# A change to a kernel

A Trainium2 kernel in Tile. Each change is traced through the code before it is run; then its result is given, and at the end why.

## The inputs

From the reference program:

~~~python
D_MODEL = 1024
BATCH = 1
SEQ = 4096
DEPTH = 2
DEC_BATCH = 8
DEC_SEQ = 16
PAST_LEN = 2048
CHUNK = 64
N_A_LAYERS = DEPTH // 2
N_B_LAYERS = DEPTH - N_A_LAYERS
D_RNN = D_MODEL
N_RG_BLOCKS = 4
RG_BLOCK = D_RNN // N_RG_BLOCKS
CONV_WIDTH = 4
RG_C = 8.0
N_HEADS = 16
HEAD_DIM = 64
N_KV_HEADS = 2
GROUP = N_HEADS // N_KV_HEADS
WINDOW = 128
WIN_CHUNKS = WINDOW // CHUNK
EPS = 1e-6
kernel_name = "yoco_rglru_swa_sink_stream_step"
_drawn_inputs = setup_inputs
def setup_inputs(seed: int = 0) -> dict:
    key = jax.random.key(seed)
    ks = iter(jax.random.split(key, 32))
    nrm = lambda shape, scale: jax.random.normal(next(ks), shape, jnp.float32) * scale
    f32 = jnp.float32
    kv_len = min(WINDOW, PAST_LEN)
    u = jax.random.uniform(next(ks), (N_A_LAYERS, D_RNN), f32, 0.9, 0.999)
    a_base = u ** (1.0 / RG_C)
    a_lambda = jnp.log(a_base) - jnp.log1p(-a_base)
    return {
        "x_prompt": nrm((BATCH, SEQ, D_MODEL), 1.0),
        "x_sample": nrm((DEC_BATCH, DEC_SEQ, D_MODEL), 1.0),
        "cache_k": nrm((DEC_BATCH, kv_len, N_KV_HEADS, HEAD_DIM), 1.0),
        "cache_v": nrm((DEC_BATCH, kv_len, N_KV_HEADS, HEAD_DIM), 1.0),
        "state_conv": nrm((N_A_LAYERS, DEC_BATCH, CONV_WIDTH - 1, D_RNN), 1.0),
        "state_rglru": nrm((N_A_LAYERS, DEC_BATCH, D_RNN), 0.5),
        "a_norm": 1.0 + nrm((N_A_LAYERS, D_MODEL), 0.02),
        "a_w_in": nrm((N_A_LAYERS, D_MODEL, 2 * D_RNN), D_MODEL ** -0.5),
        "a_conv_w": nrm((N_A_LAYERS, CONV_WIDTH, D_RNN), CONV_WIDTH ** -0.5),
        "a_conv_b": nrm((N_A_LAYERS, D_RNN), 0.02),
        "a_gate_a_w": nrm((N_A_LAYERS, N_RG_BLOCKS, RG_BLOCK, RG_BLOCK), RG_BLOCK ** -0.5),
        "a_gate_a_b": nrm((N_A_LAYERS, D_RNN), 0.02),
        "a_gate_x_w": nrm((N_A_LAYERS, N_RG_BLOCKS, RG_BLOCK, RG_BLOCK), RG_BLOCK ** -0.5),
        "a_gate_x_b": nrm((N_A_LAYERS, D_RNN), 0.02),
        "a_lambda": a_lambda,
        "a_w_out": nrm((N_A_LAYERS, D_RNN, D_MODEL), D_RNN ** -0.5),
        "kv_norm": 1.0 + nrm((D_MODEL,), 0.02),
        "w_kv": nrm((D_MODEL, 2 * N_KV_HEADS * HEAD_DIM), D_MODEL ** -0.5),
        "k_norm": 1.0 + nrm((HEAD_DIM,), 0.02),
        "b_norm": 1.0 + nrm((N_B_LAYERS, D_MODEL), 0.02),
        "b_w_in": nrm((N_B_LAYERS, D_MODEL, 2 * N_HEADS * HEAD_DIM), D_MODEL ** -0.5),
        "q_norm": 1.0 + nrm((N_B_LAYERS, HEAD_DIM), 0.02),
        "sinks": nrm((N_B_LAYERS, N_HEADS), 0.5),
        "b_w_out": nrm((N_B_LAYERS, N_HEADS * HEAD_DIM, D_MODEL), (N_HEADS * HEAD_DIM) ** -0.5),
    }
def setup_inputs(seed=0):
    import zlib
    import numpy as np
    out = dict(_drawn_inputs(seed))
    spreads = {}
    factors = {'a_norm': 2.806,
     'a_gate_a_b': 8.0,
     'a_gate_x_b': 7.769,
     'kv_norm': 2.813,
     'k_norm': 2.894,
     'b_norm': 8.0,
     'q_norm': 8.0,
     'sinks': 34.256}
    for name, (base, spread) in spreads.items():
        noise = np.random.default_rng([zlib.crc32(name.encode()), seed]).standard_normal(out[name].shape)
        drawn = base * np.exp(spread * noise) if base else spread * noise
        out[name] = __import__('jax').numpy.asarray(drawn.astype(out[name].dtype))
    for name, factor in factors.items():
        out[name] = (out[name] * factor).astype(out[name].dtype)
    return out
~~~

## The kernel

This version passes the check below. Parts that the changes do not touch are left out, as marked.

~~~python
# ... lines 1 to 4 stand in the diff
from concourse.masks import make_identity
from concourse._compat import with_exitstack
F16 = mybir.dt.float16
BF16 = mybir.dt.bfloat16
F32 = mybir.dt.float32
U32 = mybir.dt.uint32
I32 = mybir.dt.int32
AF = mybir.ActivationFunctionType
OP = mybir.AluOpType
AX = mybir.AxisListType.X
PSUM = bass.MemoryType.PSUM
DRAM = bass.MemoryType.DRAM
P = 128
KT = 8
NB = 256
NS = 128
EPS = 1e-6
XS = 64.0
V_AN, V_CW, V_CB, V_BA, V_BX, V_LAM, V_KN, V_BN, V_QN = 0, 1, 5, 6, 7, 8, 9, 10, 11
OGS = 2.0 ** -39 * (1 - 2.0 ** -9)
PASSES = ((0, 0), (0, 1), (1, 0))
class Env:
    def col(self):
        self.ncol = getattr(self, "ncol", 0) + 1
        return self.cols[:, self.ncol - 1:self.ncol]
def after(e, i):
    return e.tc.issue_after(getattr(i, "ins", i))
def bc(ap, n):
    return ap.unsqueeze(2).to_broadcast([ap.shape[0], ap.shape[1], n])
def pow2_floor(e, m, div, lo, tag):
    nc = e.nc
    p = e.sm.tile(list(m.shape), F32, name="p2" + tag)
    nc.vector.tensor_scalar(p, m, 1.0 / div, lo, op0=OP.mult, op1=OP.max)
    nc.vector.tensor_scalar(p.bitcast(U32), p.bitcast(U32), 0x7F800000, None, op0=OP.bitwise_and)
    return p
def rsqrt(e, v, scale, eps, tag):
    nc = e.nc
    w = list(v.shape)
    x = e.sm.tile(w, F32, name="rx" + tag)
    y = e.sm.tile(w, F32, name="ry" + tag)
    t = e.sm.tile(w, F32, name="rt" + tag)
    if isinstance(eps, float):
        nc.vector.tensor_scalar(x, v, scale, eps, op0=OP.mult, op1=OP.add)
    else:
        nc.vector.scalar_tensor_tensor(x, v, scale, eps, op0=OP.mult, op1=OP.add)
    nc.vector.tensor_scalar(t.bitcast(U32), x.bitcast(U32), 1, None, op0=OP.logical_shift_right)
    nc.vector.tensor_scalar(y.bitcast(I32), t.bitcast(I32), -1.0, float(0x5F3759DF), op0=OP.mult, op1=OP.add)
    nc.vector.tensor_scalar(x, x, -0.5, None, op0=OP.mult)
    for _ in range(3):
        nc.vector.tensor_tensor(t, y, y, op=OP.mult)
# ... lines 55 to 57 left out
def absmax_rows(e, mx, fac, tag):
    m1 = e.sm.tile([P, 1], F32, name="m1" + tag)
    e.nc.vector.tensor_tensor_reduce(mx, mx, fac, scale=1.0, scalar=2.0 ** -100, op0=OP.mult, op1=OP.max, accum_out=m1)
# ... lines 61 to 63 left out
    ps = e.ps_s.tile([P, 512], F32, name=e.t_pss)[:, :P]
    nc.tensor.matmul(ps, m1.to_broadcast([P, P]), e.ident, start=True, stop=True)
    m2 = e.sm.tile([P, 1], F32, name="m2" + tag)
    nc.vector.tensor_reduce(m2, ps, axis=AX, op=OP.max)
# ... lines 68 to 75 left out
class Prep:
# ... lines 77 to 91 left out
    def largest(self, pieces):
        e = self.e
        for i, (k, c0, c1) in enumerate(self.ranges):
# ... lines 95 to 100 left out
    def rest(self, ends):
        if isinstance(ends, list):
            for k, t in enumerate(ends):
# ... lines 104 to 115 left out
    def finish(self):
# ... lines 117 to 125 left out
        for i, (k, c0, c1) in enumerate(self.ranges[self.pool:], self.pool):
            r = self.raw[k][:, c0:c1]
            nc.gpsimd.tensor_tensor(r, r, gs[:, i:i + 1].to_broadcast([P, c1 - c0]), op=OP.mult)
        for i, (k, c0, c1) in enumerate(self.ranges):
            f, r = w[:, k].bitcast(F16), self.raw[k][:, c0:c1]
            hi, lo = f[:, c0:c1], f[:, wid + c0:wid + c1]
            if i < self.pool:
                nc.scalar.activation(hi, r, AF.Copy, scale=gs[:, i:i + 1])
                self.ready = nc.vector.scalar_tensor_tensor(lo, r, gs[:, i:i + 1], hi, op0=OP.mult, op1=OP.subtract)
            else:
                nc.scalar.activation(hi, r, AF.Copy)
                nc.gpsimd.tensor_tensor(lo, r, hi, op=OP.subtract)
        return s_, si
def part(w, k, a, c0, c1):
    n = w.shape[-1]
    return w[:, k].bitcast(F16)[:, a * n + c0:a * n + c1]
def prep_slot(e, slot, src, fac, facabs, ends, wid=512, pool=6, act=()):
    w = e.wp.tile([P, KT, wid], F32, name=f"w{slot}")
    p = Prep(e, w, src, [(k, 0, wid) for k in range(KT)], ends, pool, act)
    return p.factors(fac, facabs) if ends is not None else p
def rstd_of(e, a, b, out):
    nc = e.nc
    w = list(out.shape)
    x, y, t = (e.sm.tile(w, F32, name=f"r{c}n{w[1]}", bufs=2 if w[1] < 4 else 1) for c in "xyt")
    if b is None:
        nc.vector.tensor_scalar(x, a, 1024 * EPS, None, op0=OP.add)
    else:
        nc.vector.scalar_tensor_tensor(x, a, 1024 * EPS, b, op0=OP.add, op1=OP.add)
    nc.vector.tensor_scalar(t.bitcast(U32), x.bitcast(U32), 1, None, op0=OP.logical_shift_right)
    nc.vector.tensor_scalar(y.bitcast(I32), t.bitcast(I32), -1.0, float(0x5F3759DF + (11 << 23)), op0=OP.mult, op1=OP.add)
    nc.vector.tensor_scalar(x, x, -0.5 * 2.0 ** -22, None, op0=OP.mult)
    for i in range(3):
        nc.vector.tensor_tensor(t, y, y, op=OP.mult)
        nc.vector.tensor_tensor(t, t, x, op=OP.mult)
        last = nc.vector.scalar_tensor_tensor(out if i == 2 else y, t, 1.5, y, op0=OP.add, op1=OP.mult)
    return last
def pair_rows(e, x, r, hi, lo):
    e.nc.scalar.activation(hi, x, AF.Copy, scale=r)
    e.nc.vector.scalar_tensor_tensor(lo, x, r, hi, op0=OP.mult, op1=OP.subtract)
def squares(e, x, out):
    junk = e.tmp.tile([P, 512], BF16, name="junk", bufs=1)
    e.nc.scalar.activation(junk, x, AF.Square, accum_out=out)
def mm3(e, ps, w, x, ks, every=None):
    nc = e.nc
    for i, k in enumerate(ks):
        for j, (a, b) in enumerate(PASSES):
            nc.tensor.matmul(ps, w(k, a), x(k, b), start=(i == 0 and j == 0), stop=(i == len(ks) - 1 and j == 2))
        if (i + 1) % (every or (2 if ps.shape[-1] > NB else 4)) == 0:
            yield
def run(gen):
    for _ in gen:
        pass
def weave(gens, sides):
    i = 0
    for f in sides.get(0, ()):
        f()
    for g in gens:
        for _ in g:
            i += 1
            for f in sides.get(i, ()):
                f()
    return i
def dyn_scale(e, mx, tag):
    nc = e.nc
    with e.tc.high_priority():
        s, p = inv_scale(e, absmax_rows(e, mx, e.one8[:, 0:mx.shape[1]], tag), 13, tag)
    si = e.sm.tile([P, 1], F32, name="di" + tag)
    nc.vector.tensor_scalar(si, p, 2.0 ** -13 / XS, None, op0=OP.mult)
    return s, si
def a_weights_head(e):
    nc = e.nc
    v = e.vec
    work = e.tmp.tile([P, 2, NB], F32, name="tr", bufs=1).rearrange("p a b -> p (a b)")
    t, z, z2, acc = (work[:, KT * i:KT * i + KT] for i in range(4))
    lam = v[:, V_LAM]
    nc.scalar.activation(t, lam, AF.Abs)
    nc.scalar.activation(t, t, AF.Exp, scale=-1.0)
    nc.vector.tensor_scalar(z, t, 2.0, None, op0=OP.add)
    nc.vector.reciprocal(z, z)
    nc.vector.tensor_tensor(z, z, t, op=OP.mult)
    nc.vector.tensor_tensor(z2, z, z, op=OP.mult)
    nc.vector.tensor_scalar(acc, z2, 1.0 / 21, 1.0 / 19, op0=OP.mult, op1=OP.add)
    for d in (17, 15, 13, 11, 9, 7, 5, 3, 1):
        nc.vector.tensor_tensor(acc, acc, z2, op=OP.mult)
        nc.vector.tensor_scalar(acc, acc, 1.0 / d, None, op0=OP.add)
    nc.vector.tensor_tensor(acc, acc, z, op=OP.mult)
    nc.vector.tensor_scalar(t, lam, 0.0, None, op0=OP.min)
    nc.vector.scalar_tensor_tensor(t, acc, -2.0, t, op0=OP.mult, op1=OP.add)
    e.clh = e.keep.tile([P, KT], F32, name="clh")
    e.nclh = e.keep.tile([P, KT], F32, name="nclh")
    nc.vector.tensor_scalar(e.clh, t, 4.0, None, op0=OP.mult)
    nc.vector.tensor_scalar(e.nclh, t, -4.0, None, op0=OP.mult)
    e.hb = e.keep.tile([P, 2, KT], F32, name="hb")
    nc.vector.tensor_scalar(e.hb, v[:, V_BA:V_BX + 1], 0.5, None, op0=OP.mult)
    e.acw = e.keep.tile([P, KT], F32, name="acw")
    nc.vector.tensor_tensor(e.acw, e.vabs[:, V_CW], e.vabs[:, V_CW + 1], op=OP.add)
    for k in (2, 3):
        nc.vector.tensor_tensor(e.acw, e.acw, e.vabs[:, V_CW + k], op=OP.add)
    e.sstate = e.keep.tile([P, NB], F32, name="sstate")
    sc = e.sstate[:, 0:192].rearrange("p (j b t) -> p j b t", j=KT, b=8)
    nc.sync.dma_start(sc, e.ins["state_conv"])
    e.sconv = sc
    e.sh0 = e.sstate[:, 192:256].rearrange("p (j b) -> p j b", j=KT)
    nc.sync.dma_start(e.sh0, e.ins["state_rglru"])
# ... lines 230 to 287 left out
def a_pair_gates(e, p):
    nc = e.nc
    _, gi = e.prep[p][1].finish()
# ... lines 291 to 299 left out
class BlockA:
# ... lines 301 to 307 left out
    def load(self):
        e = self.e
        self.x = [e.tmp.tile([P, 1024], F32, name="xt", bufs=2) for _ in range(self.n // P)]
        for st, x in enumerate(self.x):
            e.load(x, self.src[st])
    def rstd(self):
# ... lines 314 to 317 left out
        for st, x in enumerate(self.x):
# ... lines 319 to 322 left out
    def norm(self):
        e, nc = self.e, self.e.nc
        self.xn = e.tmp.tile([P, 2, KT, NB], F16, name="xn", bufs=2)
        for st, x in enumerate(self.x):
            hi, lo = self.xp[st], e.tmp.tile([P, 1024], F16, name="xp", bufs=3)
            pair_rows(e, x, self.r[:, st:st + 1], hi, lo)
            for a, t in enumerate((hi, lo)):
                self.turned = nc.sync.dma_start_transpose(out=self.xn[:, a, :, st * P:(st + 1) * P], in_=t)
        self.mx = e.sm.tile([P, 4], F32, name="amax")
    def proj(self, p, half, mid=None):
        e, n = self.e, self.n
        W = e.wA[p]
        ps = e.ps_m.tile([P, 2, NB], F32, name="pm")[:, :, :n]
        for t in range(2):
# ... lines 337 to 339 left out
            run(mm3(e, ps[:, t], lambda k, a: part(W, k, a, c * P, c * P + P), lambda k, b: self.xn[:, b, k, :n],
                range(KT)))
        return ps
    def conv(self, p, mid=None):
        e, n, nc = self.e, self.n, self.e.nc
        if p == 0 and self.sample:
            hg = [e.tmp.tile([P, 512], F32, name="bw").rearrange("p (b c) -> p b c", b=4) for _ in range(2)]
# ... lines 347 to 380 left out
    def silu(self, p, mid=None):
# ... lines 382 to 384 left out
        act = nc.scalar.activation(v, pg, AF.Tanh, scale=e.sgate[p])
        e.anchor = nc.vector.scalar_tensor_tensor(v, v, 1.0, pg, op0=OP.add, op1=OP.mult), act
        self.st[p].append(v)
    def gates(self, p):
# ... lines 389 to 393 left out
        for w_, ps in enumerate((pr, pi)):
# ... lines 395 to 400 left out
        for t in range(2):
            j = 2 * p + t
            nc.scalar.activation(tr[:, t], pr[:, t], AF.Tanh, bias=e.hb[:, 0, j:j + 1], scale=e.sga[p])
            nc.scalar.activation(ti[:, t], pi[:, t], AF.Tanh, bias=e.hb[:, 1, j:j + 1], scale=e.sga[p])
            nc.scalar.activation(th[:, t], tr[:, t], AF.Tanh, bias=e.nclh[:, j:j + 1], scale=e.nclh[:, j:j + 1])
            nc.scalar.activation(a[:, t], tr[:, t], AF.Exp, bias=e.clh[:, j:j + 1], scale=e.clh[:, j:j + 1])
# ... lines 407 to 436 left out
    def split(self):
# ... lines 438 to 443 left out
        self.hl = h
        pair = lambda p, x: h[:, x, 2 * p:2 * p + 2, :n]
        for p in range(4):
            src = self.hg[p]
            hi, lo = (pair(p, x) for x in range(2))
            nc.scalar.activation(hi, src, AF.Copy, scale=s)
# ... lines 450 to 453 left out
    def out(self, u, each=False):
        e, nc, h = self.e, self.e.nc, self.hl
        st, o = divmod(u, 2)
        if st * P >= self.n:
            return
        ps = e.ps_m.tile([P, 512], F32, name="pm")
        W = e.wO[o]
        run(mm3(e, ps, lambda k, a: h[:, a, k, st * P:(st + 1) * P], lambda k, b: part(W, k, b, 0, 512), range(KT)))
        x = e.tmp.tile([P, 512], F32, name=e.t_res, bufs=e.b_res)
        with after(e, e.turned):
            e.load(x, self.src[st, :, 512 * o:512 * o + 512])
        dve = nc.vector.scalar_tensor_tensor(x, ps, self.inv[:, o:o + 1], x, op0=OP.mult, op1=OP.add)
        e.anchor = dve, e.anchor[1]
        e.store(e.x1[self.bi][st, :, 512 * o:512 * o + 512], x)
        if not u:
            self.ss1 = e.sm.tile([P, 2, 2], F32, name="ss1")
        squares(e, x, self.ss1[:, o, st:st + 1])
        self.xo.append((u, x))
        if u == 2 * self.n // P - 1 or (o and each):
            self.norm_out()
# ... lines 474 to 489 left out
def layer_a(e):
    bs = BlockA(e, -1)
    blocks = [BlockA(e, i) for i in range(e.nblk)]
    b0 = blocks[0]
    bs.load()
# ... lines 495 to 498 left out
    e.wA, e.useff, e.sgate, e.sga, e.prep = [], [], [], [], {}
    with e.tc.high_priority():
        bs.rstd()
        bs.norm()
    a_pair_load(e, 0)
    b0.load()
    a_weights_head(e)
    a_pair_in(e, 0)
    b0.rstd()
    b0.norm()
    with after(e, bs.turned):
        a_pair_gload(e, 0)
        a_pair_load(e, 1)
        a_pair_gload(e, 1)
    a_pair_gin(e, 0)
    for p in range(4):
        bs.conv(p)
        bs.silu(p)
        if p == 3:
            blocks[1].norm()
        if p:
            a_pair_gates(e, p)
        def mid():
            if p == 0:
                a_pair_gates(e, p)
            if p < 3:
                a_pair_in(e, p + 1)
        b0.conv(p, mid)
        if p < 3:
            with after(e, e.prep[p + 1][0].ready), after(e, b0.turned):
                if p < 2:
                    a_pair_load(e, p + 2)
                    a_pair_gload(e, p + 2)
                a_pair_gin(e, p + 1)
        if p:
            b0.gates(p - 1)
        b0.silu(p)
        if p == 0:
            blocks[1].load()
        elif p == 2:
            blocks[1].rstd()
        bs.gates(p)
    e.store(e.outs["s_conv"], e.sconv)
    e.store(e.outs["s_h"], e.sh0)
    e.turned = b0.turned
    with after(e, e.turned):
        a_out_load(e)
    prev = b0
    wb = b_weights(e)
    for i in range(1, e.nblk):
# ... lines 549 to 563 stand in the diff
            load_xn(e, -1, e.xs)
        b.conv(0, step)
        step()
        b.silu(0)
        if last:
            e.wQ.append(b_fetch(e, "q0", 0))
        step()
        prev.gates(3)
        if nxt:
            nxt.load()
            nxt.rstd()
        step()
# ... lines 576 to 588 stand in the diff
        step()
        if first:
            a_out_finish(e)
        if last:
            e.wG.append(b_fetch(e, "g0", 2))
        b.gates(1)
        step()
        if last:
            e.wKV = b_fetch(e, "kv", "4a")
        if first:
            bs.split()
            b.conv(3)
            b.silu(3)
            prev.split()
            for o in range(2):
                bs.out(o)
            for o in range(4):
                prev.out(o)
            b.gates(2)
            cache_load(e)
        else:
            b.conv(3, step)
            step()
# ... lines 612 to 617 stand in the diff
            step()
            if last:
                e.wG.append(b_fetch(e, "g1", 3))
                break
            b.gates(2)
            step()
            if i == 3:
                cache_max(e)
        prev = b
    b.gates(2)
    prev.out(1, True)
    b.gates(3)
    return prev, b
def cache_load(e):
    nc = e.nc
    mx = e.sm.tile([P, 3], F32, name="mxc", bufs=1)
    for i in range(3):
        t = e.tmp.tile([P, 1024], F32, name="xt", bufs=2)
        if i < 2:
            e.load(t.rearrange("p (b k) -> p b k", b=4), e.ins["cache_kT"][:, 4 * i:4 * i + 4])
        else:
            e.load(t.rearrange("p (b d) -> p b d", b=8), e.ins["cache_vT"])
        nc.vector.tensor_reduce(mx[:, i:i + 1], t, axis=AX, op=OP.max, apply_absolute_value=True)
    e.gqc, e.mk, e.mv = e.col(), e.col(), e.col()
    nc.vector.tensor_scalar(e.gqc, e.vec[:, V_QN, 0:1], 0.125, None, op0=OP.mult)
    gqa = e.sm.tile([P, 1], F32, name="gqa", bufs=1)
    nc.scalar.activation(gqa, e.gqc, AF.Abs)
    e.mc = [absmax_rows(e, mx[:, 0:2], gqa.to_broadcast([P, 2]), "c"), absmax_rows(e, mx[:, 2:3], e.one8[:, 0:1], "c")]
def cache_max(e):
    for c, m in zip((e.mk, e.mv), e.mc):
        e.nc.vector.tensor_scalar(c, absmax_all(e, m, "c"), 1.0 / XS, None, op0=OP.mult)
def b_eps(e, s, cols):
    nc = e.nc
    t = e.sm.tile([P, 1], F32, name="epst")
    nc.vector.tensor_scalar(t, s, XS, None, op0=OP.mult)
    nc.vector.tensor_tensor(t, t, t, op=OP.mult)
    nc.vector.tensor_scalar(t, t, EPS, None, op0=OP.mult)
    nc.vector.tensor_copy(cols, t.to_broadcast(list(cols.shape)))
def b_group(e, name, src, fac, facabs):
    nc = e.nc
    wid = src.shape[2]
    dst = e.dram.tile([P, KT, wid], F32, name=name)
    def piece(k):
        t = e.tmp.tile([P, 512], F32, name="bw")[:, :wid]
        e.load(t, src[:, k])
        return t
    mx = e.sm.tile([P, KT], F32, name="mx8", bufs=3)
    t = piece(0)
# ... lines 666 to 672 stand in the diff
    while not e.scale_ok:
        yield
    s, p = inv_scale(e, m1, 10, "w")
    gs = e.sm.tile([P, KT], F32, name="gs8")
    nc.vector.tensor_scalar(gs, fac, s, None, op0=OP.mult)
    s_, si = e.col(), e.col()
    nc.vector.tensor_copy(s_, s)
    nc.vector.tensor_scalar(si, p, 2.0 ** -10 / XS, None, op0=OP.mult)
    for k in range(KT):
        yield
        w = e.tmp.tile([P, 512], F32, name="bp", bufs=1)[:, :wid]
        hi, lo = (w.bitcast(F16)[:, a * wid:a * wid + wid] for a in range(2))
        nc.scalar.activation(hi, t, AF.Copy, scale=gs[:, k:k + 1])
        nc.vector.scalar_tensor_tensor(lo, t, gs[:, k:k + 1], hi, op0=OP.mult, op1=OP.subtract)
        yield
        e.store(dst[:, k], w)
        if k + 1 < KT:
            t = piece(k + 1)
    yield dst, s_, si
def b_quad(e, name, src, fac, facabs):
    nc = e.nc
    dst = e.dram.tile([8, P, 4, 512], F32, name=name)
    tile2 = lambda: e.tmp.tile([P, 512], F32, name="bw")
    def piece(i):
        t = tile2()
        e.load(t, src[i // KT][:, i % KT])
        return t
    mx = [e.sm.tile([P, KT], F32, name="mx8", bufs=3) for _ in range(2)]
    t = piece(0)
# ... lines 702 to 708 stand in the diff
    nc.vector.tensor_tensor(m1, m1, m2, op=OP.max)
    yield
    while not e.scale_ok:
        yield
    s, p = inv_scale(e, m1, 10, "w")
    gs = e.sm.tile([P, KT], F32, name="gs8")
    nc.vector.tensor_scalar(gs, fac, s, None, op0=OP.mult)
    s_, si = e.col(), e.col()
    nc.vector.tensor_copy(s_, s)
    nc.vector.tensor_scalar(si, p, 2.0 ** -10 / XS, None, op0=OP.mult)
    add = nc.gpsimd.tensor_tensor
    def pair(t, k, c, blocks):
        w = e.tmp.tile([P, 512], F32, name="bp", bufs=1).bitcast(F16).rearrange("p (a n) -> p a n", a=2)
        nc.scalar.activation(w[:, 0], t, AF.Copy)
        nc.vector.tensor_tensor(w[:, 1], t, w[:, 0], op=OP.subtract)
        for h, i in enumerate(blocks):
            d = dst[i].bitcast(F16)[:, k].rearrange("p (a n) -> p a n", a=2)
            e.store(d[:, :, 256 * c:256 * c + 256], w[:, :, 256 * h:256 * h + 256])
    for k in range(4):
        for c in range(2):
            xy = []
            for r in range(2):
                t = tile2()
                for o in range(2):
                    e.load(t[:, 256 * o:256 * o + 256], src[o][:, k + 4 * r, 256 * c:256 * c + 256])
                xy.append(t)
            yield
            for r, t in enumerate(xy):
                g = gs[:, k + 4 * r:k + 4 * r + 1].to_broadcast([P, 512])
                nc.gpsimd.tensor_tensor(t, t, g, op=OP.mult)
            x, y = xy
            pair(x, k, c, (0, 7))
            yield
            pair(y, k, c, (1, 6))
            yield
            (b11, b12), (b21, b22) = ((t[:, 0:256], t[:, 256:512]) for t in xy)
            add(b11, b12, b11, op=OP.subtract)
            add(b12, b22, b12, op=OP.subtract)
            add(b22, b22, b11, op=OP.subtract)
            add(b21, b21, b22, op=OP.subtract)
            pair(x, k, c, (4, 3))
            yield
            pair(y, k, c, (5, 2))
            yield
    yield dst, s_, si
class Ring:
    def __init__(self, e, slots, blocks, total):
        self.e, self.blocks, self.total, self.n = e, blocks, total, 0
        self.places = [w[:, 4 * h:4 * h + 4] for w in slots for h in range(2)]
        for i in (2, 3):
            self.load(i)
    def load(self, i):
        if i < self.total:
            self.e.load(self.places[i % 4], self.blocks[i % 7])
    def block(self):
        return self.places[self.n % 4]
    def next(self):
        self.n += 1
        self.load(self.n + 3)
PRODUCTS = ("xA11", "wA12", "xS2", "zS3", "xS1", "zA22", "xS4")
def strassen(e, A, x, inv, done):
    nc = e.nc
    mac = lambda t, ps: nc.vector.scalar_tensor_tensor(t, ps, inv, t, op0=OP.mult, op1=OP.add)
    banks = {}
    for i, (b, name) in enumerate((p[0], p[1:]) for p in PRODUCTS):
        first = b not in banks
        if first:
            banks[b] = e.ps_m.tile([P, 512], F32, name="pm")
        ps, W, a_ = banks[b], e.ring.block(), A[name]
        for k in range(4):
            for j, (a, c) in enumerate(PASSES):
                nc.tensor.matmul(ps, a_[:, a, k], part(W, k, c, 0, 512), start=first and k == 0 and j == 0,
                                 stop=k == 3 and j == 2,
                                 skip_group_check=True)
            if k == 1:
                yield
        e.ring.next()
        if i == 0:
            mac(x[0][0], ps)
        elif i == 1:
            mac(x[0][0], ps)
            done(0, 0)
        elif i == 2:
            u = e.big.tile([P, 1024], F32, name="xs")[:, 0:512]
            nc.scalar.activation(u, ps, AF.Copy, scale=inv)
            nc.gpsimd.tensor_tensor(x[1][0], x[1][0], u, op=OP.add)
        elif i == 3:
            mac(x[1][1], ps)
        elif i == 4:
            mac(x[1][1], ps)
            done(1, 1)
        elif i == 5:
            mac(x[1][0], ps)
            done(1, 0)
        else:
# ... lines 804 to 809 stand in the diff
    e.eps = e.keep.tile([P, 18], F32, name="epsqk")
    e.rf = e.keep.tile([P, KT], F32, name="rfo")
    e.bsg, e.sob = [], []
    e.ukv = e.col()
    def group(name, *a):
        for r in b_group(e, name, *a):
            if r is None:
                yield
        e.wb[name] = r[0]
        return r[1:]
    kn, bn = ((e.vec[:, v], e.vabs[:, v]) for v in (V_KN, V_BN))
    s, si = yield from group("kv", e.ins["w_kv"], *kn)
    nc.vector.tensor_scalar(e.ukv, si, 1.0 / XS, None, op0=OP.mult)
    b_eps(e, s, e.eps[:, 16:18])
    for g in range(2):
        s, si = yield from group(f"q{g}", e.ins["b_q"][g], *bn)
        b_eps(e, s, e.eps[:, 8 * g:8 * g + 8])
    for g in range(2):
        s, si = yield from group(f"g{g}", e.ins["b_gate"][g], *bn)
        t = e.col()
        nc.vector.tensor_scalar(t, si, 0.5 / XS, None, op0=OP.mult)
        e.bsg.append(t)
        nc.vector.tensor_scalar(e.rf[:, 4 * g:4 * g + 4], e.one8[:, 0:4], t, None, op0=OP.mult)
    for r in b_quad(e, "o", e.ins["b_w_out"], e.rf, e.rf):
        if r is None:
            yield
    e.wb["o"] = r[0]
    e.sob = [r[2], r[2]]
def b_fetch(e, name, slot):
    src = e.wb[name]
    w = e.wp.tile(list(src.shape), F32, name=f"w{slot}")
    for k in range(0, KT, 4):
        e.load(w[:, k:k + 4], src[:, k:k + 4])
    return w
def b_fetch_quad(e, name, o, slot):
    w = e.wp.tile([P, KT, 512], F32, name=f"w{slot}")
    for h, i in enumerate(((0, 1), (7, 6))[o]):
        e.load(w[:, 4 * h:4 * h + 4], e.wb[name][i])
    return w
def b_consts(e):
    nc = e.nc
    store = e.cst
    used = [0]
    def k(shape):
        n, a = 1, used[0]
        for d in shape[1:]:
            n *= d
        used[0] = a + n
        t = store[:, a:a + n]
# ... lines 859 to 914 left out
class BlockB:
    def __init__(self, e, bi, before=None):
# ... lines 917 to 919 left out
        self.V, self.Q, self.PT, self.hl, self.hs = {}, {}, {}, None, None
        self.kT = e.tmp.tile([P, 4, 384], F16, name="kT")
        self.ss, self.kf, self.qf = {}, {}, []
        self.before, self.after = before, None
# ... lines 924 to 939 left out
    def kv(self, st):
        e, nc = self.e, self.e.nc
        ps = e.ps_m.tile([P, 512], F32, name="pm")[:, :256]
        x = self.lhs(st)
        yield from mm3(e, ps, lambda k, b: x(k, b), lambda k, a: part(e.wKV, k, a, 0, 256), range(KT))
# ... lines 945 to 948 left out
        nc.scalar.activation(vt[:, 0], ps[:, 128:256], AF.Copy, scale=sc)
        nc.vector.scalar_tensor_tensor(vt[:, 1], ps[:, 128:256], sc, vt[:, 0], op0=OP.mult, op1=OP.subtract)
        if self.sample or self.last(st):
# ... lines 952 to 967 left out
    def last(self, st):
        return not self.sample and self.bi == self.e.nblk - 1 and st == 1
    def q(self, st, g):
        e, nc = self.e, self.e.nc
        ps = e.ps_m.tile([P, 512], F32, name="pm")
        x = self.lhs(st)
        yield from mm3(e, ps, lambda k, b: x(k, b), lambda k, a: part(e.wQ[g], k, a, 0, 512), range(KT))
# ... lines 975 to 982 left out
    def qk_norm(self, st):
# ... lines 984 to 988 left out
        if self.sample or self.last(st):
# ... lines 990 to 1024 left out
    def gate(self, p):
        e, n, nc = self.e, self.n, self.e.nc
        if p == 0:
            self.sg = e.big.tile([P, KT, NB], F32, name="hg")
        W = e.wG[p // 2]
        ps = e.ps_m.tile([P, 2, NB], F32, name="pm")[:, :, :n]
        for t in range(2):
            c = (p % 2) * 2 + t
            yield from mm3(e, ps[:, t], lambda k, a: part(W, k, a, c * P, c * P + P), lambda k, b: self.xn[:, k // 4, b, k % 4, :n],
                range(KT))
        sg = self.sg[:, 2 * p:2 * p + 2, :n]
        nc.scalar.activation(sg, ps, AF.Tanh, scale=e.bsg[p // 2])
        nc.vector.scalar_tensor_tensor(sg, sg, 1.0, ps, op0=OP.add, op1=OP.mult)
    def scores(self, st, c):
# ... lines 1039 to 1045 left out
        for g in range(2):
# ... lines 1047 to 1050 left out
            for j2 in (0, 2):
# ... lines 1052 to 1057 left out
                for y in range(2):
                    j = j2 + y
                    h = 4 * g + j
                    nc.vector.tensor_tensor_reduce(s_[:, y, lo:192], ps[:, y, lo:192], e.bias[:, lo:],
                                                   scale=e.nsf[:, h:h + 1], scalar=e.nsink[:, h:h + 1], op0=OP.add,
                                                   op1=OP.min, accum_out=negm[:, j:j + 1])
                    nc.scalar.activation(s_[:, y, lo:192], s_[:, y, lo:192], AF.Exp, bias=negm[:, j:j + 1], scale=-1.0,
                                         accum_out=den[:, j:j + 1])
                    ss.append(s_[:, y])
                if j2 == 0:
                    yield
# ... lines 1069 to 1072 left out
            for j in range(4):
                hi = ph[:, j, hi0:hi0 + 192]
                nc.scalar.activation(hi[:, lo:], ss[j][:, lo:192], AF.Copy, scale=ri[:, j:j + 1])
# ... lines 1076 to 1083 left out
            yield
    def values(self, st, c):
# ... lines 1086 to 1096 left out
        for i, (b, V) in enumerate(prods):
# ... lines 1098 to 1102 left out
    def split(self, q0, q1):
        e, nc = self.e, self.e.nc
        if self.hl is None:
            self.hl = e.big.tile([P, 4, 2, 4, P], F16, name="hghl")
        st, q = divmod(q0, P)
        q = slice(q, q + q1 - q0)
        def pair(hl, src):
            nc.scalar.activation(hl[:, :, 0, :, q], src, AF.Copy)
            for i in range(src.shape[1]):
                nc.gpsimd.tensor_tensor(hl[:, i, 1, :, q], src[:, i], hl[:, i, 0, :, q], op=OP.subtract)
        sg = self.sg.rearrange("p (h k) t -> p h k t", h=2)
        if st == 0:
            pair(self.hl[:, 0:2], sg[:, :, :, q])
            return
        if self.hs is None:
            self.hs = e.tmp.tile([P, 3, 2, 4, P], F16, name="hs", bufs=1)
# ... lines 1119 to 1125 left out
        pair(self.hl[:, 2:3], sg[:, 1:2, :, q0:q1])
        pair(self.hs, S[:, 1:4])
        pair(self.hl[:, 3:4], S[:, 0:1])
    def sample_scores(self, j):
# ... lines 1130 to 1136 left out
        for src, x0, x1, f in ((raw, 0, 256, e.fcs), (rv, 256, 384, e.vs)):
            nc.scalar.activation(c_[:, :, 0, x0:x1], src, AF.Copy, scale=f)
# ... lines 1139 to 1141 left out
        yield
        for x in range(2):
# ... lines 1144 to 1152 left out
                for h in range(2):
                    nc.tensor.matmul(ps[:, g, 128:144], ql, kT[:, 2 * g + h, 16 * b:16 * b + 16], start=h == 0, stop=h == 1)
            for g in range(2):
                nc.vector.tensor_tensor_reduce(s2[:, g], ps[:, g, 0:144], e.bias_s[:, g], scale=e.nsfs[:, g:g + 1],
                                               scalar=e.nsink_s[:, g:g + 1], op0=OP.add, op1=OP.min,
                                               accum_out=negm[:, g:g + 1])
                nc.scalar.activation(s2[:, g], s2[:, g], AF.Exp, bias=negm[:, g:g + 1], scale=-1.0, accum_out=den[:, g:g + 1])
            ri = softmax_inv(e, negm, e.nsink_s, den)
            for g in range(2):
                for x0, x1, h0, l0 in ((0, 128, 0, 128), (128, 144, 256 + 16 * (b % 4), 320 + 16 * (b % 4))):
                    w = x1 - x0
                    nc.scalar.activation(ph[:, 2 * x + g, h0:h0 + w], s2[:, g, x0:x1], AF.Copy, scale=ri[:, g:g + 1])
                    nc.vector.scalar_tensor_tensor(ph[:, 2 * x + g, l0:l0 + w], s2[:, g, x0:x1], ri[:, g:g + 1],
                                                   ph[:, 2 * x + g, h0:h0 + w], op0=OP.mult, op1=OP.subtract)
            yield
        pT = e.tmp.tile([P, 4, 3, P], F16, name="pT")
        nc.sync.dma_start_transpose(out=pT.rearrange("p a b c -> p (a b) c"), in_=ph.rearrange("p a b -> p (a b)"))
        self.PT[j] = pT, c_
        yield
    def sample_values(self, j):
        e, nc = self.e, self.e.nc
        vx = self.V[0][1]
        pT, c_ = self.PT.pop(j)
        if j % 2 == 0:
            self.po = e.ps_v.tile([P, 4, 128], F32, name="po")
        po = self.po
        for x in range(2):
            vc = lambda h, g: c_[:, x, h, 256 + 64 * g:320 + 64 * g]
            vn = lambda h, g: vx[:, (2 * j + x) // 4, h, 64 * g:64 * g + 64]
            prods = [(0, vc, 0), (0, vc, 1), (1, vc, 0), (2, vn, 0), (2, vn, 1)]
            for i, (blk, V, h) in enumerate(prods):
                for g in range(2):
                    nc.tensor.matmul(po[64 * g:64 * g + 64, 2 * (j % 2) + x], V(h, g), pT[:, 2 * x + g, blk], start=i == 0,
                                     stop=i == 4)
        if j % 2 == 0:
            return
        pv = po.rearrange("p b (i t) -> p b i t", t=16)
        for i in range(KT):
            og = self.sg[:, i, 32 * (j - 1):32 * (j + 1)].rearrange("p (b t) -> p b t", t=16)
            nc.vector.scalar_tensor_tensor(og, pv[:, :, i], OGS, og, op0=OP.mult, op1=OP.mult)
    def out(self, o):
        e, nc, hl = self.e, self.e.nc, self.hl
        ps = e.ps_m.tile([P, 512], F32, name="pm")
        W = e.wOb[o]
        yield from mm3(e, ps, lambda k, a: hl[:, k // 4, a, k % 4], lambda k, b: part(W, k, b, 0, 512), range(KT), 1)
        x = self.load_x(0, o)
        nc.vector.scalar_tensor_tensor(x, ps, e.oi[o][1], x, op0=OP.mult, op1=OP.add)
        e.store(e.outs["ys"][0, :, 512 * o:512 * o + 512], x)
    def out_all(self):
        e = self.e
        x = [[self.load_x(st, o) for o in range(2)] for st in range(2)]
        names = ("A11", "A12", "A22", "S1", "S2", "S3", "S4")
        A = {m: self.hl[:, i] if i < 4 else self.hs[:, i - 4] for i, m in enumerate(names)}
        done = lambda st, o: e.store(e.outs["yp"][self.bi][st, :, 512 * o:512 * o + 512], x[st][o])
        yield from strassen(e, A, x, e.oi[0][0], done)
def softmax_inv(e, negm, nsink, den):
    nc = e.nc
    w = list(den.shape)
    d = e.sm.tile(w, F32, name=f"d{w[1]}")
    r = e.sm.tile(w, F32, name=f"ri{w[1]}")
    nc.vector.tensor_tensor(d, negm, nsink, op=OP.subtract)
    nc.scalar.activation(d, d, AF.Exp)
    nc.vector.tensor_tensor(d, d, den, op=OP.add)
    nc.vector.tensor_scalar(d, d, 2.0 ** -10, None, op0=OP.mult)
    nc.vector.reciprocal(r, d)
    return r
def layer_b(e, prev, tail):
    with after(e, e.turned):
        e.store(e.outs["s_old"], e.ins["cache_tail"])
    e.cc0 = e.tmp.tile([P, 2, 2, 384], F16, name="cc0", bufs=1)
    bs = BlockB(e, -1)
    bs.xn = e.xs
    b0 = BlockB(e, 0)
    prev.out(2, True)
    prev.out(3, True)
    run(bs.q(0, 0))
    e.store(e.outs["p_h"], e.carry)
    run(bs.kv(0))
    tail.split()
    run(bs.q(0, 1))
    bs.qk_norm(0)
    e.wOb = []
    sc = [bs.sample_scores(j) for j in range(4)]
    step = lambda j, n=1: [next(sc[j]) for _ in range(n)]
    step(0)
    tail.out(0)
    run(bs.gate(0))
    b0.load_xn()
    tail.out(1)
    run(bs.gate(1))
    tail.out(2)
    e.wOb.append(b_fetch_quad(e, "o", 0, 5))
    step(0)
    step(1)
    run(bs.gate(2))
    step(0, 2)
    tail.out(3)
    e.wOb.append(b_fetch_quad(e, "o", 1, 6))
    step(1)
    run(bs.gate(3))
    step(1, 2)
    bs.sample_values(0)
    step(2)
    units = [(0, 0), (0, 1), (1, 0), (1, 1)]
    last, nxt = None, b0
    for i in range(e.nblk + 1):
        b = nxt
        nxt = BlockB(e, i + 1, b) if i + 1 < e.nblk else None
        sides = {}
        at = lambda i, f: sides.setdefault(i, []).append(f)
        def score_at(gen, first, step, n=4):
            for j in range(n):
                at(int(first + step * j), lambda: next(gen, None))
        def value_at(blk, u, pos):
            at(pos, lambda: blk.values(*u))
            at(pos, lambda: blk.split(P * u[0] + 64 * u[1], P * u[0] + 64 * u[1] + 64))
        if b is None:
            value_at(last, (1, 0), 0)
            value_at(last, (1, 1), 2)
            weave([last.out_all()], sides)
            break
        if last is not None:
            score_at(last.scores(1, 1), 0, 3)
            value_at(last, (1, 0), 8)
            value_at(last, (1, 1), 20)
        else:
            at(5, lambda: step(2))
            at(6, lambda: bs.sample_values(1))
            at(6, lambda: step(3))
            at(7, lambda: step(2, 2))
            at(10, lambda: step(3))
            at(12, lambda: step(3, 2))
            at(14, lambda: bs.sample_values(2))
# ... lines 1286 to 1292 stand in the diff
            for j, u in enumerate(units):
                score_at(b.scores(*u), 20 + 8 * j, 2)
            value_at(b, (0, 0), 38)
            value_at(b, (0, 1), 45)
        if nxt:
            at(2, nxt.load_xn)
# ... lines 1299 to 1306 stand in the diff
@with_exitstack
def tile_kernel(ctx, tc, ins, outs):
    nc = tc.nc
    e = Env()
    e.nc, e.tc, e.ins, e.outs = nc, tc, ins, outs
    e.nblk = ins["xp"].shape[0]
    pool = lambda name, bufs, **k: ctx.enter_context(tc.tile_pool(name=name, bufs=bufs, **k))
    e.keep = pool("keep", 1)
    e.sm = pool("sm", 2)
    e.wp = pool("wp", 1)
    e.big = pool("big", 1)
    e.dram = pool("dram", 1, space=DRAM)
    e.load = lambda o, i: nc.sync.dma_start(o, i)
    e.store = lambda o, i: nc.sync.dma_start(o, i)
    e.cols = e.keep.tile([P, 96], F32, name="cols")
    e.one8 = e.keep.tile([P, KT], F32, name="one8")
    nc.vector.memset(e.one8, 1.0)
    e.ident = e.keep.tile([P, P], F32, name="ident")
    make_identity(nc, e.ident)
    nc.vector.tensor_scalar(e.ident, e.ident, XS, None, op0=OP.mult)
    e.vec = e.keep.tile([P, 12, KT], F32, name="vec")
    nc.sync.dma_start(e.vec, ins["vecs"])
    e.cst = e.keep.tile([P, 1184], F32, name="cst")
    e.x1 = {b: e.dram.tile([2 if b >= 0 else 1, P, 1024], F32, name=f"x1_{b}") for b in range(-1, e.nblk)}
    e.xq = {b: e.dram.tile([2 if b >= 0 else 1, 2, P, 2, 512], F16, name=f"xq_{b}") for b in range(-1, e.nblk)}
    ctx.enter_context(tc.manual_schedule(engines={mybir.EngineType.PE}))
    with ExitStack() as a:
        e.t_res, e.b_res, e.t_pair, e.b_pair = "xr", 4, "xp", 3
        e.t_pss = "pss"
        e.tmp = a.enter_context(tc.tile_pool(name="tmpa", bufs=2))
        psum = lambda name, bufs: a.enter_context(tc.tile_pool(name=name, bufs=bufs, space=PSUM))
        e.ps_m, e.ps_g, e.ps_s = psum("psm", 5), psum("psg", 2), psum("pss", 1)
        prev, tail = layer_a(e)
    with ExitStack() as b:
        e.t_res, e.b_res, e.t_pair, e.b_pair = "xt", 4, "qh", 2
        e.t_pss = "po"
        e.tmp = b.enter_context(tc.tile_pool(name="tmpb", bufs=2, reuse_waits="tile"))
        psum = lambda name, bufs: b.enter_context(tc.tile_pool(name=name, bufs=bufs, space=PSUM, reuse_waits="tile"))
        e.ps_m, e.ps_a, e.ps_v = psum("psm", 4), psum("psa", 2), psum("psv", 2)
        e.ps_s = e.ps_v
        layer_b(e, prev, tail)
def pack(inputs):
    import numpy as np
    g = {k: np.asarray(v) for k, v in inputs.items()}
    c = np.ascontiguousarray
    r = {}
    xp = g["x_prompt"][0]
    nb = xp.shape[0] // NB
    r["xp"] = c(xp.reshape(nb, 2, P, 1024))
    r["xs"] = c(g["x_sample"].reshape(1, P, 1024))
# ... lines 1357 to 1380 left out
    ps = f(16) * f(2) ** (np.arange(1, 17) // 2).astype(f)
# ... lines 1382 to 1397 left out
def unpack(o):
    import numpy as np
# ... lines 1400 to 1410 left out
def kernel(**inputs):
    import concourse.bacc as _bacc
    from concourse.bass_utils import run_bass_kernel_spmd as _run
# ... lines 1414 to 1423 left out
~~~

## The check

Each version is built for the chip and then run in the instruction-level simulator with its race detector on. The run must end, and the outputs must be finite and agree with the reference within bounds. A version can fail by a data race, a semaphore race, a deadlock, NaN or inf, wrong values, a read of memory that it has not written, or a refusal by the build. The simulator fills memory that was never written with NaN and refuses most reads of bytes that still belong to an earlier tile. Tile gives a tile its slot at its first write; tiles of one tag take their slots in the order in which the code first writes them, while other ready work may be reordered; a deadlock over slots is found when the kernel is built.

## Change 1, to the kernel above

~~~diff
--- before.py
+++ after.py
@@ -1,4 +1,5 @@
 from contextlib import ExitStack
+from itertools import chain
 import concourse.bass as bass
 import concourse.tile as tile
 from concourse import mybir
@@ -549,15 +550,15 @@
         b = blocks[i]
         nxt = blocks[i + 1] if i + 1 < e.nblk else None
         first, last = i == 1, nxt is None
-        def step(scale=False):
-            e.scale_ok = scale
+        e.scale_ok = True
+        def step():
             if i > 1:
                 with after(e, e.anchor[0]), after(e, e.anchor[1]):
                     next(wb, None)
         if last:
             e.scale_ok = True
             left = sum(1 for _ in wb)
-            print("LEFT", left)
+            assert not left, left
             e.wQ, e.wG = [], []
             b_consts(e)
             e.xs = e.big.tile([P, 1024], F32, name="xs").bitcast(F16).rearrange("p (o a k t) -> p o a k t", o=2, a=2, k=4)
@@ -576,13 +577,14 @@
         b.conv(1, step)
         step()
         b.silu(1)
-        step(True)
+        step()
         if last:
             e.wQ.append(b_fetch(e, "q1", 1))
         b.gates(0)
         if nxt:
             nxt.norm()
         step()
+        e.scale_ok = False
         b.conv(2, step)
         step()
         b.silu(2, None if first else prev.split)
@@ -612,6 +614,7 @@
             for o in range(1 if last else 4):
                 prev.out(o, last)
                 step()
+            e.scale_ok = True
             if last:
                 e.store(e.outs["p_conv"], e.hist)
             b.silu(3)
@@ -666,7 +669,6 @@
     for k in range(KT):
         yield
         nc.vector.tensor_reduce(mx[:, k:k + 1], t, axis=AX, op=OP.max, apply_absolute_value=True)
-        yield
         t = piece((k + 1) % KT)
     m1 = absmax_rows(e, mx, facabs, "w")
     yield
@@ -702,7 +704,6 @@
     for i in range(2 * KT):
         yield
         nc.vector.tensor_reduce(mx[i // KT][:, i % KT:i % KT + 1], t, axis=AX, op=OP.max, apply_absolute_value=True)
-        yield
         if i + 1 < 2 * KT:
             t = piece(i + 1)
     m1, m2 = (absmax_rows(e, m, facabs, "w") for m in mx)
@@ -804,6 +805,15 @@
             mac(x[0][1], ps)
             done(0, 1)
         yield
+def in_turn(a, b):
+    gens = [a, b]
+    while gens:
+        for g in list(gens):
+            for _ in range(2):
+                if next(g, 0) == 0:
+                    gens.remove(g)
+                    break
+                yield
 def b_weights(e):
     nc = e.nc
     e.wb = {}
@@ -1286,7 +1296,7 @@
             at(19, lambda: bs.sample_values(3))
         if nxt:
             for j, u in enumerate(units[:3]):
-                score_at(b.scores(*u), 22 + (10 if last else 8) * j, 2.5 if last else 2)
+                score_at(b.scores(*u), *((24 + 9 * j, 2.25) if last else (22 + 8 * j, 2)))
             value_at(b, (0, 0), 40)
             value_at(b, (0, 1), 50)
         else:
@@ -1299,8 +1309,11 @@
         dense = [b.kv(0), b.kv(1)] + [b.q(st, g) for st in range(2) for g in range(2)]
         if last is None:
             at(19, lambda: bs.split(0, NS))
-        out = [last.out_all()] if last else [bs.out(o) for o in range(2)]
-        weave(dense + [b.gate(p) for p in range(4)] + out, sides)
+        gates = chain(*[b.gate(p) for p in range(4)])
+        if last:
+            weave(dense + [in_turn(gates, last.out_all())], sides)
+        else:
+            weave(dense + [gates, bs.out(0), bs.out(1)], sides)
         if last is None:
             e.ring = Ring(e, e.wOb, e.wb["o"], 7 * e.nblk)
         last = b
~~~

### Trace

1. Hunks in order.
 - `chain` is imported.
 - `step` loses its argument; `e.scale_ok` is set by position in the block. It gates `inv_scale` in `b_group`/`b_quad`, which uses a PSUM scratch.
 - `print("LEFT", left)` becomes `assert not left, left`.
 - `scale_ok` goes False before `conv(2)` and True after the `prev.out` loop.
 - One `yield` per reduced piece goes from `b_group` and `b_quad` (tags `bw`, `mx8`).
 - `in_turn` is new and alternates two generators.
 - `score_at` positions become 24+9j with step 2.25 when `last` exists.
 - Gates and `out_all` are now woven two steps at a time (PSUM tag `pm`, SBUF `hg`, `hghl`, `hs`, the result tiles, the ring).

2. Is `e.scale_ok` defined before `while not e.scale_ok`? `b_weights(e)` returns a generator whose body starts at the first `next(wb, None)`, at i=2. The line `e.scale_ok = True` ran at i=1. Defined.

3. Can the new assert fire? Yields passed up by `b_group`: 8 reductions, 1 after `m1`, 8×2 in the second pass, so 25; five groups give 125. `b_quad`: 16 + 1 + 8×5 = 57. Total 182 plus waiting steps. nblk is 4096/256 = 16, so blocks i=2..14 do the work, 13 of them. Printed direct `step()` calls per block: 3 up to `nxt.rstd`, then after `conv(1)`, after `silu(1)`, after `nxt.norm`, after `conv(2)`, after `silu(2)`, after `gates(1)`, after `conv(3)`, 4 in the out loop, after `silu(3)`, after `gates(2)`: 16. Four `conv` calls also take `step` as `mid`; how often each calls it is left out. At one call each the block has 20, 260 in all. A wait on `scale_ok` costs at most the steps from `conv(2)` to the end of the out loop, about 10; six waits give 60, and 182+60 = 242. The assert appears to hold, with the unseen calls of `mid` as the reservation.

4. Does a removed yield break the `bw` tiles? The reduction of `t` is traced before `t = piece(...)` rebinds it; two slots serve one live piece and the next. The removed yield affected placement only.

5. Does `inv_scale` at more places tie a knot on PE? Its input `m1` is traced at least one step earlier, and `after(e, e.anchor[...])` points only to already traced instructions. No later PE work is needed by it in the printed lines. The body of `inv_scale` is left out.

6. Does `in_turn` end correctly? The generators yield None, and `None == 0` is False; exhaustion returns 0, so `remove` and `break` follow. The loop runs over `list(gens)`, so removing is safe. When one side is exhausted the other continues.

7. How many yields does each part have? `mm3` yields every 2 k where the last dimension exceeds 256, otherwise every 4. `kv`: width 256, 2 yields, two of them 4. `q`: width 512, 4 yields, four of them 16. Dense ends at i=20. `gate(p)`: `ps[:, t]` has width 256, 2 yields per t, 4 per gate, 16 in all. `strassen`: one at `k == 1` and one at the end of each of 7 products, 14. Total 50, as before.

8. PSUM `pm`, 4 slots. First writes after dense: gate0, x, w, gate1, z, gate2, gate3. While x is held (products 0 to 6) and z (3 to 5), one gate tile and a slot freed by w remain. Slots come from a free pool, so gate2 can take w's slot rather than x's. At most x, z and two gate tiles are live together: four.

9. Is `hg` free for gate0? `value_at(last, (1, 1), 20)` runs at i=20, so the previous block's `values` and `split` are traced before gate0. `out_all` reads `hl` and `hs`, not `sg`, and both are complete by then. That direction holds.

10. Where do the gates now fall? The generators alternate by two: gates at 21-22, strassen 23-24, gates 25-26, and so on. By hand:
 - gate0 t=0 at 21,22; t=1 at 25,26.
 - gate1 at 29,30 and 33,34.
 - gate2 at 37,38 and 41,42.
 - gate3 at 45,46 and 49,50.
 Each gate writes `sg[:, 2p:2p+2]` (Tanh, then the multiply) only after its last yield, when it is resumed. Gate0's write thus comes at the resume for 29, gate1's at the resume for 37, gate2's at the resume for 45, and gate3's after 50. Before the change all 16 gate yields were 21..36, and gate3's write came before 37.

11. Who reads `sg`, and when? The unchanged lines say `value_at(b, (0, 0), 40)` and `value_at(b, (0, 1), 50)`, with `(0, 0)` at 38 in the last block. `value_at` queues `blk.values(*u)` and then `blk.split(...)`. At i=40 `split(0, 64)` runs: `sg = self.sg.rearrange("p (h k) t -> p h k t", h=2)`, and with `st == 0`, `pair(self.hl[:, 0:2], sg[:, :, :, q])`. That reads all eight k of columns 0..63. At this point only k 0..3 are written, by gate0 and gate1. k 4..7 belong to gate2 and gate3, not yet traced.

12. Could anything else write k 4..7 first? `self.sg` is a fresh tile from `e.big.tile(..., name="hg")` at `p == 0`. The printed writers are the gate's two instructions. The body of `values` is partly left out; if it multiplies PSUM into `sg` as `sample_values` does (`og` is both input and output), it reads the same missing slices itself before `split`. A plain product alone without the gate would leave later gates overwriting it.

13. Can Tile's dependency tracking mend the order? It follows the traced accesses: a read traced before the write becomes write-after-read, so gate2's write waits behind the split's read. The read really comes first on every schedule.

14. What are the bytes? `big` has one buffer, so the new `hg` takes the slot of the previous block's `sg` (i=1: block 0's). k 4..7 therefore still hold an earlier tile's data. At i=0 `last is None`, the gates still run as a chain before `bs.out`, taking 21..36, so the first trip is clean. The fault arises at i=1 and repeats to i=15, where at 38 gate2 is also unfinished. At i=50 `(0, 1)` also precedes gate3's write, since `weave` runs sides before resuming the generator.

15. Remaining: the `score_at` starts for (0,0) are 24,26,28,30, before the value at 40; for (0,1) 33,35,37,39, before 50; for (1,0) 42..48. These are consistent. The ring still advances once per product in order.

16. Weighing: the assert is unlikely to fire and the PSUM slots suffice. The certain fault is the use of `sg[:, 4:8]` of block 1 at position 40, before gates 2 and 3 are traced. It should be met as a read of bytes not written in this tile and still belonging to the earlier one; wrong values would follow if the read were allowed.

Verdict before the run: it reads memory that it has not written, or goes out of bounds (chance of passing: 4 in 100).

### Result

The version read memory that it had not written, or went out of bounds.

~~~text
RuntimeError: Attempt to read data for sbuf tensor hg_18585 (id: 1759) accessed memory that's potentially conflicting with
  - hg_17623 (line 1038, id: 1650)
~~~

## Trying a fix

Steps 10, 11 and 14 found this fault: hg_18585 (id 1759) is the new block's `sg`, read too early; hg_17623 (id 1650), to which line 1038 belongs, is the earlier one. All four gates must be traced before the first `values`, also in the last block.

~~~diff
--- before.py
+++ after.py
@@ -807,9 +807,9 @@
         yield
 def in_turn(a, b):
-    gens = [a, b]
+    gens = [(a, 4), (b, 1)]
     while gens:
         for g in list(gens):
-            for _ in range(2):
-                if next(g, 0) == 0:
+            for _ in range(g[1]):
+                if next(g[0], 0) == 0:
                     gens.remove(g)
                     break
@@ -1298,10 +1298,10 @@
             for j, u in enumerate(units[:3]):
                 score_at(b.scores(*u), *((24 + 9 * j, 2.25) if last else (22 + 8 * j, 2)))
-            value_at(b, (0, 0), 40)
+            value_at(b, (0, 0), 41)
             value_at(b, (0, 1), 50)
         else:
             for j, u in enumerate(units):
-                score_at(b.scores(*u), 20 + 8 * j, 2)
-            value_at(b, (0, 0), 38)
+                score_at(b.scores(*u), 22 + 8 * j, 1.5)
+            value_at(b, (0, 0), 41)
             value_at(b, (0, 1), 45)
         if nxt:
~~~

Gate yields fall at 21-24, 26-29, 31-34 and 36-39, so gate3 writes `sg` on the resume for 41, before the sides there. The last block's scores end at 50, and its third unit finishes at 42, after the values at 41. PSUM `pm` holds at most x, one bank of w or z and two gates. The new risk is slot pressure from the shifted scores, in left-out lines; it weighs little. Chance of passing: 86 in 100.

The patched version passed the check.

The pass agrees with the count by which four gate yields to one of `last.out_all()` put the last gate's write before the values at 41; the patched version was not run on a chip. It cures the fault and keeps the interleaving, but gives up the even two-by-two alternation. The last block's new score positions were not tested alone, so their need is unproven. "before the first `values`" partly rests on left-out lines; `split` is printed.

## Why change 1 failed

The rule comes from the code and the message: a read traced before its write takes the previous tile's bytes, because `big` has one buffer and the later write waits behind the read. Whether the read in `split` or one inside the partly hidden `values` raised the message is not named. Before the change the gates filled 21 to 36, ahead of both. A chip would use the previous block's values there, so results would be wrong (not run).

The trace in hindsight. Steps 10 and 11 decided it: gate writes at the resumes for 29, 37, 45 and after 50, set against a full-width read at 40. Step 14 gave the stale owner, which the message confirms. The result settles step 3's doubt: `assert not left, left` did not fire, since the run reached layer B's `hg`. The build also finished, so no slot deadlock in `pm` (step 8) was found, and the patched version passed with another order of `pm` tiles. Steps 3 and 5 rested on left-out lines (the calls of `mid`, the body of `inv_scale`), and step 12 guessed at `values`; none of them carried the finding.

To carry over. When generators are re-interleaved while side work stays at fixed positions, list the position at which each producer's final write is resumed and compare it with every position that reads any of the bytes it writes.
